# A change to a kernel

A Trainium2 kernel in Tile. Each change is traced through the code before it is run; then its result is given, and at the end why.

## The inputs

From the reference program:

~~~python
D_MODEL = 1024
BATCH = 1
SEQ = 2048
DEPTH = 1
DEC_BATCH = 8
DEC_SEQ = 4
PAST_LEN = 16384
PAGE_SIZE = 128
HGRN_HEADS = 8
HGRN_DK = 128
HGRN_DV = 128
HGRN_FDIM = HGRN_HEADS * HGRN_DK
HGRN_WIDTH = HGRN_HEADS * HGRN_DV
MLSTM_HEADS = 4
MLSTM_DH = 256
MLSTM_WIDTH = MLSTM_HEADS * MLSTM_DH
D_MIX = HGRN_WIDTH + MLSTM_WIDTH
CONV_WIDTH = 4
QKV_BLOCK = 4
CHUNK = 64
EPS = 1e-6
IN_SIZES = (HGRN_FDIM, HGRN_FDIM, HGRN_WIDTH, HGRN_WIDTH, MLSTM_WIDTH, MLSTM_WIDTH, MLSTM_WIDTH, MLSTM_HEADS, MLSTM_HEADS)
W_IN_COLS = sum(IN_SIZES)
SPLIT_IDX = tuple(int(s) for s in np.cumsum(IN_SIZES)[:-1])
FGATE_OFFSET = W_IN_COLS - MLSTM_HEADS
kernel_name = "hymba_hgrn2_mlstm_adaln_step"
F32 = jnp.float32
_first_inputs = setup_inputs
_narrow_inputs = setup_inputs
~~~

The reference program's inputs, by name, type and shape:

~~~text
x_prompt: float32 [1, 2048, 1024]
x_sample: float32 [8, 4, 1024]
c_prompt: float32 [1, 1024]
c_sample: float32 [8, 1024]
state_hgrn: float32 [1, 8, 8, 128, 128]
state_mlstm_C: float32 [1, 8, 4, 256, 256]
state_mlstm_n: float32 [1, 8, 4, 256]
state_mlstm_m: float32 [1, 8, 4]
state_mlstm_conv: float32 [1, 8, 3, 1024]
w_ada: float32 [1, 1024, 3072]
b_ada: float32 [1, 3072]
norm_g: float32 [1, 1024]
w_in: float32 [1, 1024, 7176]
b_in: float32 [1, 7176]
hgrn_lb_logits: float32 [2, 1024]
hgrn_norm_g: float32 [1, 1024]
mlstm_conv_w: float32 [1, 4, 1024]
mlstm_conv_b: float32 [1, 1024]
mlstm_wq: float32 [1, 256, 4, 4]
mlstm_wk: float32 [1, 256, 4, 4]
mlstm_wv: float32 [1, 256, 4, 4]
mlstm_norm_g: float32 [1, 1024]
mlstm_skip: float32 [1, 1024]
w_out: float32 [1, 2048, 1024]
final_g: float32 [1024]
~~~

## The kernel

This version passes the check below. Parts that the changes do not touch are left out, as marked.

~~~python
from collections import deque
from contextlib import ExitStack
import concourse.bass as bass
import concourse.tile as tile
from concourse import mybir
from concourse._compat import with_exitstack
F32 = mybir.dt.float32
F32R = mybir.dt.float32r
I32 = mybir.dt.int32
BF16 = mybir.dt.bfloat16
AF = mybir.ActivationFunctionType
ALU = mybir.AluOpType
PSUM = bass.MemoryType.PSUM
DRAM = bass.MemoryType.DRAM
P = 128
D = 1024
KD = D // P
NPR = 2048
NSEQ = 8
SLEN = 4
NSM = NSEQ * SLEN
SEG = 512
NSEG = NPR // SEG
CH = 128
HC = CH // 2
NCH = SEG // CH
SAMPLED = (2, 1, 0, 3)
HH = 8
HM = 4
DH = 256
EPS = 1e-6
NEG = -1.0e30
LB_MIN = 0.34
XMIN = -43.0
OQ, OF, OI, OZ, OMU, OMZ, OMO, OMI = (1024 * i for i in range(8))
UNITS = {"v": ("v", OI, 0, True), "f": ("f", OF, 0, False), "F": ("f", OF, 1, False), "q": ("q", OQ, 0, False),
         "Q": ("q", OQ, 1, False), "z": ("z", OZ, 0, False), "Z": ("z", OZ, 1, False), "u": ("mu", OMU, 0, False),
         "U": ("mu", OMU, 1, False), "m": ("mz", OMZ, 0, False), "M": ("mz", OMZ, 1, False), "o": ("mo", OMO, 0, True)}
ORDER = (("vfzqFQZuUmMo", "vfqFQzuUZmMo", "vfqFQzuUmMZo", "vfqFQzZuUmMo"),
# ... lines 40 to 42 left out
ACT_SET = "natural_log_exp_and_others"
def bcast_ap(ap, n):
    return bass.AP(tensor=ap.tensor, offset=ap.offset, ap=[[0, n]] + [list(x) for x in ap.ap])
@with_exitstack
def tile_hymba_step(ctx, tc, *args):
    nc = tc.nc
    fl = ctx.enter_context(tc.tile_pool(name="flag", bufs=1))
    flag = fl.tile([1, 1], I32, name="flag")
    hymba_step(tc, flag, False, *args)
    low = nc.values_load(flag[0:1, 0:1], min_val=0, max_val=1)
    with tc.If(low > 0):
        hymba_step(tc, None, True, *args)
@with_exitstack
def hymba_step(ctx, tc, flag, halved, x_prompt, x_sample, c_prompt, c_sample, state_hgrn, state_C, state_n, state_m,
# ... lines 57 to 66 left out
    outc = ctx.enter_context(tc.tile_pool(name="outc", bufs=1))
    dram = ctx.enter_context(tc.tile_pool(name="dram", bufs=1, space=DRAM))
    con = left.enter_context(tc.tile_pool(name="con", bufs=1))
    wk_p = left.enter_context(tc.tile_pool(name="work", bufs=1))
    ring = ctx.enter_context(tc.tile_pool(name="ring", bufs=1, side="right"))
    hpool = right.enter_context(tc.tile_pool(name="hpool", bufs=1, side="right"))
    psr = ctx.enter_context(tc.tile_pool(name="psr", bufs=8, space=PSUM))
    nc.scalar.preload_act_table_set(ACT_SET)
    def act(out, in_, func, bias=0.0, scale=1.0, accum=None):
        kw = {} if accum is None else {"accum_out": accum}
        nc.scalar.activation(out, in_, func, bias=bias, scale=scale, **kw)
    def sigmoid(out, in_, bias=0.0):
        act(out, in_, AF.Exp, scale=-1.0, bias=bias)
        act(out, out, AF.Ln, bias=1.0)
        act(out, out, AF.Exp, scale=-1.0)
    vec, pool, pe, sync = nc.vector, nc.gpsimd, nc.tensor, nc.sync
    def stack_k(t, src, scale=None):
        hi, lo = t[0:NSM], t[NSM:2 * NSM]
        if scale is None:
            vec.tensor_copy(hi, src)
            vec.tensor_tensor(lo, src, hi.bitcast(F32), op=ALU.subtract)
        else:
            vec.tensor_scalar(hi, src, scale, None, op0=ALU.mult)
            vec.scalar_tensor_tensor(lo, src, scale, hi.bitcast(F32), op0=ALU.mult, op1=ALU.subtract)
        act(t[2 * NSM:4 * NSM], t[0:2 * NSM], AF.Copy)
    def stack_v(t, src):
        act(t[0:NSM], src, AF.Copy)
        act(t[NSM:2 * NSM], src, AF.Copy)
        vec.tensor_tensor(t[2 * NSM:3 * NSM], src, t[0:NSM].bitcast(F32), op=ALU.subtract)
        vec.tensor_tensor(t[3 * NSM:4 * NSM], src, t[0:NSM].bitcast(F32), op=ALU.subtract)
    def pscale(out, in_, sc):
        pool.tensor_scalar(out, in_, sc, 0.0, op0=ALU.mult, op1=ALU.add)
    def ps_tile(nm="r"):
        return psr.tile([P, 512], F32, tag="r", name=nm)
    def M(nm, w=SEG + NSM, p=P):
        return wk_p.tile([p, w], F32, tag="M", name=nm, bufs=11)
    def Bt(nm, shape):
        return wk_p.tile(shape, F32, tag="B", name=nm, bufs=9)
    def S2(nm, shape, bufs=6):
        return wk_p.tile(shape, F32, tag="S", name=nm, bufs=bufs)
    def small(nm, shape, bufs=2, dt=F32):
        return wk_p.tile(shape, dt, tag=nm, name=nm, bufs=bufs)
    jp = wk_p.tile([P, P], I32, tag="S", name="jp", bufs=6)
    pool.iota(jp, pattern=[[1, P]], base=0, channel_multiplier=-1)
    ident = outc.tile([P, P], F32, name="ident")
    vec.tensor_scalar(ident, jp, 0.0, None, op0=ALU.is_equal)
    causal = con.tile([P, P], F32, name="causal")
    vec.tensor_scalar(causal, jp, 0.0, None, op0=ALU.is_ge)
    amask = con.tile([P, P], F32, name="amask")
    vec.tensor_scalar(amask, jp, 0.0, NEG, op0=ALU.is_lt, op1=ALU.mult)
    epsc = outc.tile([P, 1], F32, name="epsc")
    vec.memset(epsc, EPS)
    one0 = con.tile([P, 3], F32, name="one0")
    vec.memset(one0, 0.0)
    vec.memset(one0[:, 0:1], 1.0)
    onesm = con.tile([P, P], F32, name="onesm")
    vec.memset(onesm, 1.0 / P)
    def onehot(n, g, nm):
        a = S2(nm + "i", [P, n]).bitcast(I32)
        pool.iota(a, pattern=[[-g, n]], base=0, channel_multiplier=1)
        lo = S2(nm + "l", [P, n])
        hi = con.tile([P, n], F32, name=nm)
        vec.tensor_scalar(lo, a, 0.0, None, op0=ALU.is_ge)
        vec.tensor_scalar(hi, a, float(g - 1), None, op0=ALU.is_le)
        vec.tensor_tensor(hi, hi, lo, op=ALU.mult)
        return hi
    oh4 = onehot(32, 4, "oh4")
    ohx = con.tile([P, NSEQ], F32, name="ohx")
    vec.tensor_reduce(ohx, oh4.rearrange("p (r b) -> p b r", b=NSEQ), axis=mybir.AxisListType.X, op=ALU.add)
    sel = con.tile([P, 3, NSM], F32, name="sel")
    vec.tensor_reduce(sel[:, 2], ident.rearrange("p (g m) -> p m g", m=NSM), axis=mybir.AxisListType.X, op=ALU.add)
    quad = con.tile([P, 2], F32, name="quad")
# ... lines 139 to 144 left out
    causal_s = con.tile([NSM, NSEQ, SLEN], F32, name="causal_s")
    vec.tensor_tensor(causal_s, causal[:NSM, :NSM].rearrange("p (s t) -> p s t", t=SLEN),
                      oh4[:NSM, :NSEQ, None].to_broadcast([NSM, NSEQ, SLEN]), op=ALU.mult)
    amask_s = con.tile([NSM, NSM], F32, name="amask_s")
    vec.tensor_scalar(amask_s, causal_s.rearrange("p s t -> p (s t)"), -1.0, -NEG, op0=ALU.add, op1=ALU.mult)
    def reset_mask(t, step, eng):
        eng.memset(t, 1.0)
        eng.memset(t[:, :SEG].rearrange("p (c t) -> p c t", t=step)[:, :, 0:1], 0.0)
        eng.memset(t[:, SEG:].rearrange("p (c t) -> p c t", t=SLEN)[:, :, 0:1], 0.0)
    hmask = con.tile([P, SEG + NSM], BF16, name="hmask")
# ... lines 155 to 159 left out
    def raw_tile():
        return ring.tile([P, D], F32, tag="raw", name="raw", bufs=2 if halved else 3)
    def load_raw(src, c0):
        t = raw_tile().rearrange("p (k m) -> p k m", k=KD)
        sync.dma_start(t, src[:, c0:c0 + P].rearrange("(k p) m -> p k m", p=P))
        return t
    def split(raw, hi, lo, eng=pool):
        act(hi, raw, AF.Copy)
        eng.tensor_tensor(lo, raw, hi.bitcast(F32), op=ALU.subtract)
    class Unit:
        def __init__(self, c0, wide, src=w_in, kept=None, again=False):
            self.c0, self.wide, self.src, self.kept, self.again = c0, wide, src, kept, again
            self.raw = {}
        def load(self, j):
            if not self.again:
                self.raw[j] = load_raw(self.src, self.c0 + P * j)
        def alloc(self):
            if self.wide:
                self.half = [ring.tile([P, KD // 2, 2, 2 * P], F32R, tag="w8", name="wh8", bufs=4) for _ in range(2)]
                self.parts = [x.rearrange("p k a m -> p (k a m)") for x in self.half]
            else:
                t = ring.tile([P, 2, KD, P], F32R, tag="w8", name="w8", bufs=4)
                self.hi, self.lo = t[:, 0], t[:, 1]
                self.parts = [t.rearrange("p a k m -> p (a k m)")]
        def both(self, k):
            return self.half[k // 4][:, k % 4]
        def keep(self):
            if self.kept is not None and not self.again:
                for i, x in enumerate(self.parts):
                    sync.dma_start(self.kept[i], x.bitcast(F32))
        def split(self, j, eng):
            if self.again:
                sync.dma_start(self.parts[j].bitcast(F32), self.kept[j])
                return
            c = slice(P * j, P * j + P)
            raw, e = self.raw.pop(j), eng if self.src is w_in else vec
            if self.wide:
                for a, t in enumerate(self.half):
                    split(raw[:, 4 * a:4 * a + 4], t[:, :, 0, c], t[:, :, 1, c], e)
            else:
                split(raw, self.hi, self.lo, e)
    cols = con.tile([P, P], F32, name="cols")
# ... lines 202 to 205 left out
    vec.tensor_scalar(acol[:, KD:2 * KD], acol[:, KD:2 * KD], 1.0, None, op0=ALU.add)
    def C(nm, k):
        return cols[:, col[nm] + k:col[nm] + k + 1]
    def C8(nm):
        return cols[:, col[nm]:col[nm] + 8]
    NB = 1 + NSEQ
# ... lines 212 to 219 left out
    ML = 32 + NB + 1
    scs = con.tile([P, KD, ML], F32R, name="scs")
    def gate_prep():
        vec.tensor_copy(scs[:, :, :32], sct)
        vec.tensor_tensor(scs[:, :, 32:], sct[:, :, :NB + 1], scs[:, :, :NB + 1].bitcast(F32), op=ALU.subtract)
# ... lines 225 to 227 left out
    row_loads = []
    def load_rows(src, n, nm):
        nonlocal off
        row_loads.append((rows[off:off + n, :P], src))
        col[nm] = off
        off += n
# ... lines 234 to 246 left out
    lbw = con.tile([P, 6, KD], F32, name="lbw")
    lb, oml, noml = (con.tile([P, KD], F32, name=n) for n in ("lb", "oml", "noml"))
    def cols_prep():
        pt = ps_tile()
        pe.transpose(pt[:, :P], rows[:, :P], ident)
        vec.tensor_copy(cols, pt[:, :P])
# ... lines 253 to 267 left out
    def flag_prep():
        pt = ps_tile()
        pe.transpose(pt[:1, :P], lbw[:, 5, 0:1], ident)
        vec.tensor_reduce(lbw[0:1, 5, 1:2], pt[:1, :P], axis=mybir.AxisListType.X, op=ALU.min)
        vec.tensor_scalar(flag, lbw[0:1, 5, 1:2], LB_MIN, None, op0=ALU.is_lt)
        yield
    bdw = con.tile([P, 3, KD, 4], F32, name="bdw")
    def bd_fill(dst, n, k, eng):
        eng.tensor_tensor(dst.rearrange("p (g j) -> p g j", j=4), bdw[:, n, k, None, :].to_broadcast([P, 32, 4]),
                          oh4[:, :, None].to_broadcast([P, 32, 4]), op=ALU.mult)
    bdd = dram.tile([P, KD, 2, P], F32, name="bdd")
    gw = M("gw", KD * 36).rearrange("p (k m) -> p k m", k=KD)
    gst = con.tile([P, KD, 100], F32R, name="gst")
    vec.memset(gw, 0.0)
    gb = con.tile([36, 1], F32, name="gb")
# ... lines 283 to 286 left out
    W_T = SEG + NSM
    hhi = hpool.tile([P, KD, W_T + NSM], F32R, name="hhi")
    hlo = hpool.tile([P, KD, W_T + NSM], F32R, name="hlo")
    msh = con.tile([P, KD, 1 + NSEQ], F32, name="msh")
    msc = con.tile([P, KD, 1 + NSEQ], F32, name="msc")
    grow = dram.tile([1 + NSEQ, D], F32, name="grow")
    def x_tiles(s):
        res = [(x_prompt[0, s * SEG + c * CH:s * SEG + (c + 1) * CH], c * CH, CH) for c in range(NCH)]
        if s == 0:
            res.append((x_sample.rearrange("b t d -> (b t) d"), SEG, NSM))
        return res
    def x_load(s, c):
        src, t0, n = x_tiles(s)[c]
        xt = Bt("xt", [P, D])
        sync.dma_start(xt[:n], src)
        return xt, t0, n
    rstd = [con.tile([P, NCH + 1], F32, name=f"rstd{i}") for i in range(2)]
    def x_square(s, c, xt, n):
        ss = small("xss", [P, 2], 4)
        for g in range(2):
            junk = ps_tile("junk")
            act(junk[:n], xt[:n, 512 * g:512 * g + 512], AF.Square, accum=ss[:n, g:g + 1])
        vec.tensor_tensor(rstd[s % 2][:n, c:c + 1], ss[:n, 0:1], ss[:n, 1:2], op=ALU.add)
    def x_rstd(s, c=None, n=P):
        r = rstd[s % 2][:n, :NCH] if c is None else rstd[s % 2][:n, c:c + 1]
        act(r, r, AF.Ln, scale=1.0 / D, bias=epsc[:r.shape[0]])
        act(r, r, AF.Exp, scale=-0.5)
    def x_stats(s):
        for c in range(NCH):
            xt, t0, n = x_load(s, c)
            yield
            yield
            x_square(s, c, xt, n)
            yield
        x_rstd(s)
    def x_scale(s, c, xt, n):
        pscale(xt[:n], xt[:n], rstd[s % 2][:n, c:c + 1])
    def x_transpose(xt, n, g):
        ps = ps_tile("pxt")
        for q in range(4):
            k = 4 * g + q
            pe.transpose(ps[:, q * CH:q * CH + n], xt[:n, k * P:k * P + P], ident[:n, :n])
        return ps.rearrange("p (q t) -> p q t", q=4)[:, :, :n]
    def x_modulate(xt, t0, n, pss=None, eng=pool, mid=None):
        sts = []
        for g in range(2):
            ps = pss[g] if pss else x_transpose(xt, n, g)
            st = S2("hst", [P, 4, CH])
            for q in range(4):
                k = 4 * g + q
                if n == CH:
                    if g:
                        act(st[:, q], ps[:, q], AF.Identity, scale=msc[:, k, 0:1], bias=msh[:, k, 0:1])
                    else:
                        vec.tensor_scalar(st[:, q], ps[:, q], msc[:, k, 0:1], msh[:, k, 0:1],
                                          op0=ALU.mult, op1=ALU.add)
                else:
                    v = st[:, q, :n].rearrange("p (b t) -> p b t", t=SLEN)
                    vec.tensor_tensor(v, ps[:, q].rearrange("p (b t) -> p b t", t=SLEN),
                                      msc[:, k, 1:, None].to_broadcast([P, NSEQ, SLEN]), op=ALU.mult)
                    vec.tensor_tensor(v, v, msh[:, k, 1:, None].to_broadcast([P, NSEQ, SLEN]), op=ALU.add)
            sts.append((st[:, :, :n], slice(4 * g, 4 * g + 4)))
        if mid:
            mid()
        t = slice(t0, t0 + n)
        for g, (st, ks) in enumerate(sts):
            if g or eng is None:
                act(hhi[:, ks, t], st, AF.Copy)
            else:
                eng.tensor_copy(hhi[:, ks, t], st)
        for st, ks in sts:
            vec.tensor_tensor(hlo[:, ks, t], st, hhi[:, ks, t].bitcast(F32), op=ALU.subtract)
            if n < CH:
                vec.tensor_tensor(hhi[:, ks, W_T:], st, hhi[:, ks, t].bitcast(F32), op=ALU.subtract)
    def sampled(s, i):
        return i == SAMPLED[s]
    def width(smp):
        return W_T if smp else SEG
    def blocks(smp):
        return [(0, W_T // 2), (W_T // 2, W_T // 2)] if smp else [(0, SEG)]
    def toks(smp):
        return [(c, c * CH, CH) for c in range(NCH)] + ([(NCH, SEG, NSM)] if smp else [])
    def fill(junk, n):
        for _ in range(n):
            pe.matmul(junk[:, :P], ident, ident)
    def ada_load(k):
        t = ring.tile([P, 2 * D], F32, tag="w8", name="wada", bufs=4)
        sync.dma_start(t, w_ada[k * P:k * P + P, :2 * D])
        return t
    def ada_rows(step):
        junk, acc = ps_tile("fill"), ps_tile("pada")
        fill(junk, 10)
        w = {k: ada_load(k) for k in range(4)}
        for k in range(KD):
            step(k)
            t = w.pop(k)
            for q in range(4):
                pe.matmul(acc[32 * q:32 * q + 32], sct[:, k], t[:, 512 * q:512 * q + 512], start=(k == 0),
                          stop=(k == KD - 1), skip_group_check=True)
            fill(junk, 5 if k < KD - 1 else 3)
            if k + 4 < KD:
                w[k + 4] = ada_load(k + 4)
        return acc
    def ada_shift_scale(acc):
        r = Bt("arows", [P, 512])
        vec.tensor_copy(r, acc)
        ps = ps_tile("padt")
        for c in range(4):
            pe.transpose(ps[:, c * P:c * P + P], r[:, c * P:c * P + P], ident)
        v = ps.rearrange("p (c q b) -> p q c b", c=4, q=4)
        for x, dst in ((0, msh), (1, msc)):
            vec.tensor_tensor(dst.rearrange("p (g c) b -> p g c b", g=2), v[:, 2 * x:2 * x + 2, :, :NB],
                              acol[:, x * KD:x * KD + KD].rearrange("p (g c) -> p g c", g=2)[:, :, :, None]
                              .to_broadcast([P, 2, 4, NB]), op=ALU.add)
        vec.tensor_tensor(msc, msc, C8("norm_g")[:, :, None].to_broadcast([P, KD, NB]), op=ALU.mult)
    def ada_gate(g, u):
        Q = 2 * P
# ... lines 404 to 415 left out
    if halved:
        same = {n: onehot(P // n, n, f"same{n}") for n in (64, 32, 16, 8, 4, 2)}
        hE, hqE = (con.tile([P, SEG + NSM], F32, name=n) for n in ("hE", "hqE"))
    sdr = dram.tile([HH, P, P], F32, name="sdr")
    cdr = dram.tile([HM, P, 2, DH + 2], F32, name="cdr")
    def state():
        return small("Sc", [P, P], 3)
    def state_load(s, h):
        if not s:
            return None
        t = state()
        sync.dma_start(t, sdr[h])
        return t
    mcar = con.tile([HM, 1], F32, name="mcar")
    vec.memset(mcar, 0.0)
    mutail = con.tile([P, KD, 3], F32, name="mutail")
    vec.memset(mutail, 0.0)
    ctail = con.tile([P, KD, 3 + 3 * NSEQ], F32, name="ctail")
    nst = con.tile([P, NSEQ, HM, 2], F32, name="nst")
    chist = con.tile([P, KD, 3 * NSEQ], F32, name="chist")
    atm = [con.tile([P, NCH, CH], F32, name=f"atm{i}") for i in range(2)]
    for a in atm:
        vec.memset(a, 0.0)
    atms = [con.tile([NSM, NSM], F32, name=f"atms{i}") for i in range(2)]
    for a in atms:
        vec.memset(a, 0.0)
    ydr = [dram.tile([2 * D, SEG], F32, name=f"ydr{s}") for s in range(NSEG)]
    yds = dram.tile([2 * D, NSM], F32, name="yds")
    rdr = [dram.tile([HM, width(s == 0)], F32, name=f"rdr{s}") for s in range(NSEG)]
    zcs = con.tile([NSM, 4, HM], F32, name="zcs")
    zq = con.tile([P, 2, HM], F32, name="zq")
    decs = con.tile([P, HM, NSEQ], F32, name="decs")
    ddr = [dram.tile([HM, NCH + NSEQ], F32, name=f"ddr{s}") for s in range(NSEG)]
    def proj_ct(smp, u, evac):
        for b, (t0, n) in enumerate(blocks(smp)):
            ps = ps_tile("pct")
            i = 0
            for k in range(KD):
                for w, h in ((u.hi, hhi), (u.lo, hhi), (u.hi, hlo)):
                    pe.matmul(ps[:, :n], w[:, k, :], h[:, k, t0:t0 + n], start=(i == 0), stop=(i == 3 * KD - 1))
                    i += 1
                if k == 3 and len(blocks(smp)) == 1:
                    yield
            evac(ps, t0, n)
            yield
# ... lines 461 to 492 left out
    def drain(g=None):
        while rec and (g is None or g in rec):
            pump()
    def store(dst, src):
        stores.append((1, lambda: sync.dma_start(dst, src)))
    def v_masked(v4, vc):
        vx = wk_p.tile([P, NSEQ, P], F32R, tag="B", name="vexp", bufs=9)
        pool.tensor_tensor(vx, v4[:, None, vc].bitcast(F32).to_broadcast([P, NSEQ, P]),
                           ohx[:, :, None].to_broadcast([P, NSEQ, P]), op=ALU.mult)
        return vx
    def hgrn(s, h, d):
        smp = sampled(s, h // 2)
        W = width(smp)
# ... lines 506 to 508 left out
        S = state_load(s, h)
        tn, hq, (v, v4), vc = d["tn"], d["hq"], d["v"], d["vc"]
        G = M("G")
# ... lines 512 to 515 left out
        def decays():
            vec.tensor_tensor_scan(G[:, :W], hmask[:, :W], G[:, :W], 0.0, op0=ALU.mult, op1=ALU.add)
            vec.tensor_copy(mid, g4[:, :, 0, CH // 2 - 1:CH // 2])
            vec.tensor_tensor(g4[:, :, 0], g4[:, :, 0], mid.to_broadcast([P, NCH, CH // 2]), op=ALU.subtract)
            pool.tensor_scalar(tn[:, :W], tn[:, :W], noml[:, h:h + 1], oml[:, h:h + 1], op0=ALU.mult, op1=ALU.add)
# ... lines 521 to 532 left out
        def scaled():
            vec.tensor_tensor(beta[:, :NCH - 1], sm[:, 0:NCH - 1], sm[:, NCH + 1:2 * NCH], op=ALU.mult)
            vec.tensor_tensor(Ep[:, :W], hq[:, :W], Ep[:, :W], op=ALU.mult)
            vec.tensor_tensor(tn[:, :W], tn[:, :W], G[:, :W], op=ALU.mult)
# ... lines 537 to 570 left out
        R = [None] * NCH
        if not first:
            R[0] = small("R", [P, P], 4)
            pscale(R[0], S, sm[:, NCH:NCH + 1])
        for c in range(NCH):
            pc = pp[:, c * CH:c * CH + CH]
# ... lines 577 to 590 left out
        for c in range(NCH):
            t = slice(c * CH, c * CH + CH)
            pe.matmul(po[:, t], at[:, c], v[:, c, vc], start=True, stop=R[c] is None)
            if R[c] is not None:
                pe.matmul(po[:, t], qt[:, t], R[c], start=False, stop=True)
        ops = None
        if smp:
            ops = hgrn_sample(sq, v4[:, vc], as4)
            for g in range(2):
# ... lines 600 to 602 left out
                vec.tensor_tensor(sv, sv, pu.rearrange("p (s v) -> p s v", s=4), op=ALU.add)
            pool.tensor_tensor(S0, S0, sm[:, 2 * NCH:, None].to_broadcast([P, NSEQ, P]), op=ALU.mult)
            store(hgrn_s[0, :, h].rearrange("b k v -> k b v"), S0)
        yield from hgrn_out(s, h, po, ops)
    def hgrn_queries(S0, q):
        pq = ps_tile("pqs")
        for b in range(NSEQ):
            pe.matmul(pq[NSM * (b % 4):NSM * (b % 4) + NSM, P * (b // 4):P * (b // 4) + P], q[:, SEG:SEG + NSM], S0[:, b],
                      skip_group_check=True)
        sq = small("sqq", [P, 2, P], 1)
        act(sq, pq[:, :2 * P].rearrange("p (a v) -> p a v", a=2), AF.Copy)
        return sq
    def hgrn_sample(sq, v, a):
        pos = ps_tile("pos")
        pe.matmul(pos[:, :NSM], v, a, start=True, stop=False, skip_group_check=True)
        for g in range(2):
            pe.matmul(pos[:, :NSM], sq[:, g], sel[:, g], start=False, stop=(g == 1), skip_group_check=True)
        ops = small("ops", [P, NSM])
        act(ops, pos[:, :NSM], AF.Copy)
        return ops
    def halves(t, w):
        x = t.rearrange("p (b t) -> p b t", t=w)
        return x, x[:, :, w // 2 - 1:w // 2].to_broadcast(list(x.shape))
    def hgrn_halved(s, h, d):
        smp = sampled(s, h // 2)
        W = width(smp)
# ... lines 629 to 631 left out
        S = state_load(s, h)
        tn, hq, (v, v4), vc = d["tn"], d["hq"], d["v"], d["vc"]
        G = M("G")
# ... lines 635 to 640 left out
        for w in (128, 64, 32, 16, 8, 4, 2, 1):
            e = W if w <= SLEN else SEG
            if w > 1:
                x, ref = halves(G[:, :e], w)
                E = hE[:, :e].rearrange("p (b t) -> p b t", t=w)
                vec.tensor_tensor(E, x, ref, op=ALU.subtract)
                vec.scalar_tensor_tensor(hE[:, :e], hE[:, :e], -1.0, hE[:, :e], op0=ALU.mult, op1=ALU.min)
                act(hE[:, :e], hE[:, :e], AF.Exp)
# ... lines 649 to 657 left out
            for c in range(NCH):
# ... lines 659 to 663 left out
                else:
                    vec.copy_predicated(at[:, c].rearrange("p (g t) -> p g t", t=w),
                                        same[w].bitcast(I32)[:, :, None].to_broadcast([P, P // w, w]),
                                        pa[:, t].rearrange("p (g t) -> p g t", t=w))
            if smp and w <= SLEN:
                pss = ps_tile("pss")
                pe.matmul(pss[:NSM, :NSM], kw[:, SEG:], qw[:, SEG:])
# ... lines 671 to 688 left out
        for t0, n, w, o in ((0, SEG, CH, 0),) + (((SEG, NSM, SLEN, 2 * NCH),) if smp else ()):
# ... lines 690 to 692 left out
            vec.tensor_tensor(kd[:, t0:t0 + n].rearrange("p (b t) -> p b t", t=w),
                              end.to_broadcast([P, n // w, w]), x, op=ALU.subtract)
        act(kd[:, :W], kd[:, :W], AF.Exp)
        vec.tensor_tensor(kd[:, :W], tn[:, :W], kd[:, :W], op=ALU.mult)
# ... lines 697 to 714 left out
        R = [None] * NCH
# ... lines 716 to 730 left out
        for c in range(NCH):
            t = slice(c * CH, c * CH + CH)
            pe.matmul(po[:, t], at[:, c], v[:, c, vc], start=True, stop=R[c] is None)
            if R[c] is not None:
                pe.matmul(po[:, t], qg[:, t], R[c], start=False, stop=True)
        ops = None
# ... lines 737 to 746 left out
    def hgrn_out(s, h, po, ops):
        smp = ops is not None
        W = width(smp)
        on = M("on")
# ... lines 751 to 764 left out
        yield
        while ("z", h) not in hd:
            yield
        sz = hd.pop(("z", h))
# ... lines 769 to 778 left out
        def finish():
            vec.tensor_tensor(sz[:, :W], sz[:, :W], y[:, :W], op=ALU.mult)
            vec.scalar_tensor_tensor(y[:, :SEG], pn, C("hg", h), sz[:, :SEG], op0=ALU.mult, op1=ALU.mult)
            if smp:
                vec.scalar_tensor_tensor(ops, ops, C("hg", h), sq, op0=ALU.mult, op1=ALU.mult)
                vec.tensor_tensor(y[:, SEG:W], ops, sz[:, SEG:W], op=ALU.mult)
            y_store(s, h, y, W)
# ... lines 786 to 788 left out
    def y_store(s, k, y, W):
        r = slice(k * P, k * P + P)
        store(ydr[s][r, :], y[:, :SEG])
        if W > SEG:
            store(yds[r, :], y[:, SEG:W])
    def gates(s):
        smp = s == 0
        W = width(smp)
        g = {}
        iy, xf, lf, mmask = M("gi"), M("gf"), M("glf"), M("gmask")
        reset_mask(mmask[:HM], CH, pool)
        for t0, n in blocks(smp):
            ps = ps_tile("pg")
# ... lines 802 to 813 left out
        yield
        vec.scalar_tensor_tensor(l4, x4, 0.0, l4, op0=ALU.min, op1=ALU.subtract)
        b = xf
        b4 = b[:HM, :W]
# ... lines 818 to 846 left out
        Z = M("gZ")
        pool.memset(Z, 0.0)
        m4 = mt[:HM, :W]
        vec.tensor_tensor(Z[0:4, :W], i4, b4, op=ALU.subtract)
        vec.tensor_scalar(Z[96:100, :W], m4, -1.0, None, op0=ALU.mult)
        vec.tensor_tensor(m4, b4, m4, op=ALU.subtract)
        r = mt
        yield
# ... lines 855 to 894 left out
        if smp:
# ... lines 896 to 900 left out
            vec.tensor_copy(decs, dec[:, :, NCH:])
        gd[s] = (zc, dec)
        yield
    gd = {}
    def conv(s, i, j, d):
        smp = sampled(s, i)
        W = width(smp)
# ... lines 908 to 935 left out
    def mlstm_prep(s, i, d):
        smp = sampled(s, i)
        W = width(smp)
        mu, xc = d["mu"], d["xc"]
        bm = small("bm", [P, 2, 2, P], 1)
        sync.dma_start(bm, bdd[:, 2 * i:2 * i + 2])
        zc, dec = gd[s]
        d["Cc"] = small("Cc", [P, 2, DH + 2], 1)
        if s:
# ... lines 945 to 951 left out
        vx = d["vx"] = [wk_p.tile([P, NCH, DH + 2], F32R, tag="B", name=f"vx{a}", bufs=9) for a in range(2)]
        for a in range(2):
            vec.tensor_copy(vx[a][:, :, DH:], one0[:, None, a:a + 2].to_broadcast([P, NCH, 2]))
        for c2 in range(0, NCH, 2):
# ... lines 956 to 961 left out
            act(hi, ps.rearrange("p (c v) -> p c v", c=2), AF.Copy)
            vec.tensor_tensor(lo, ps.rearrange("p (c v) -> p c v", c=2), hi.bitcast(F32), op=ALU.subtract)
        if smp:
            ps = ps_tile("pv")
# ... lines 966 to 979 left out
        dv = dm[:, :SEG].rearrange("p (c t) -> p c t", t=CH)
        pool.tensor_tensor(dv, dv, amask[:, None, :].to_broadcast([P, NCH, CH]), op=ALU.add)
        for c in range(NCH):
            act(dm[:, c * CH:c * CH + CH], dm[:, c * CH:c * CH + CH], AF.Exp, bias=zc[:, c, 0, i:i + 1])
# ... lines 984 to 987 left out
    def mlstm(s, i, d):
        last, smp = s == NSEG - 1, sampled(s, i)
        W = width(smp)
        while s not in gd:
            yield
        zc, dec = gd[s]
        yield from mlstm_prep(s, i, d)
        xc, vx, q, dm, Cc = d["xc"], d["vx"], d["q"], d["dm"], d["Cc"]
        num = Bt("num", [P, NCH, DH + 1])
        first = s == 0
        def head(c):
# ... lines 999 to 1007 left out
            vec.tensor_tensor(dm[:, t], ps[:, :CH], dm[:, t], op=ALU.mult)
            carry = not (first and c == 0)
            ch = small("Ch", [P, 2, 2, DH + 2], 1, F32R) if carry else None
            if carry:
# ... lines 1012 to 1014 left out
            vec.scalar_tensor_tensor(xw[:, 1], ps[:, CH:CH + 2 * P], wc, xw[:, 0].bitcast(F32), op0=ALU.mult,
                                     op1=ALU.subtract)
            if carry:
                vec.tensor_tensor(ch[:, 1], Cc, ch[:, 0].bitcast(F32), op=ALU.subtract)
            vec.tensor_tensor(st[:, 1], dm[:, t], st[:, 0].bitcast(F32), op=ALU.subtract)
            if not carry:
                return st, xw, None, None
            qs = small("qs", [P, 2, 2, CH], 2, F32R)
            act(qs[:, 0], q[:, :, t], AF.Copy)
            vec.tensor_tensor(qs[:, 1], q[:, :, t], qs[:, 0].bitcast(F32), op=ALU.subtract)
            return st, xw, qs, ch
        def mm3(out, a, b, c):
            for q, (x, y) in enumerate(((0, 0), (1, 0), (0, 1))):
                pe.matmul(out[:, :DH + 2], a[:, x], b[y][:, c], start=(q == 0), stop=(q == 2))
# ... lines 1029 to 1031 left out
        for c in range(NCH):
# ... lines 1033 to 1035 left out
            mm3(p1, st, vx, c)
            inter = not (first and c == 0)
            if inter:
                p2 = ps_tile("p2")
                for j in range(2):
                    for n, (x, y) in enumerate(((0, 0), (1, 0), (0, 1))):
                        pe.matmul(p2[:, :DH + 2], qs[:, x, j], ch[:, y, j], start=(j == 0 and n == 0),
                                  stop=(j == 1 and n == 2))
            pcs = []
            for j in range(2):
# ... lines 1046 to 1069 left out
        else:
            store(cdr[i], Cc)
        while "tho" not in d:
            yield
        while "szm_ready" not in d:
            yield
        yield from mlstm_out(s, i, d, num, nums)
# ... lines 1077 to 1086 left out
        def cs_load(b):
            if 4 <= b < first:
                cs = raw_tile().rearrange("p (j v) -> p j v", j=2)[:, :, :DH + 1]
            else:
                cs = S2("cs", [P, 2, DH + 1])
            cst[b] = cs
            sync.dma_start(cs[:, :, :DH], state_C[0, b, i].rearrange("(j p) v -> p j v", p=P))
            vec.tensor_copy(cs[:, :, DH], nst[:, b, i])
        def cs_store(b):
            cs = cst.pop(b)
            sync.dma_start(C_s[0, b, i].rearrange("(j p) v -> p j v", p=P), cs[:, :, :DH])
        def kx_make(b):
            kx = small("kx", [P, DH], 2, F32R)
            vec.tensor_scalar(kx, ks.bitcast(F32), ohx[:, b:b + 1], None, op0=ALU.mult)
            return kx
# ... lines 1102 to 1160 left out
    def mlstm_final_state(i, Cc):
        bd = S2("bdf", [P, 2, P])
        for j in range(2):
            bd_fill(bd[:, j], 1, 2 * i + j, pool)
        yield
        co = S2("co", [P, 2, DH + 1])
# ... lines 1167 to 1173 left out
    def mlstm_out(s, i, d, num, nums):
        last, smp = s == NSEG - 1, sampled(s, i)
        W = width(smp)
        zc, _ = gd[s]
        xc, szm, (tho, ths) = d["xc"], d["szm"], d["tho"]
        sets = [(num, P, NCH, tho, zc[:, :NCH, 3, i])]
        if smp:
            sets.append((nums, NSM, 1, ths[:NSM, None, :], zcs[:, 3, i:i + 1]))
        for nm, n, nch, og, floor in sets:
            f = small("fin", [P, 4, NCH], 3)
            den, rh, ss, kap = (f[:n, a, :nch] for a in range(4))
            dcol = nm[:n, :, DH]
            vec.scalar_tensor_tensor(den, dcol, -1.0, dcol, op0=ALU.mult, op1=ALU.max)
            vec.tensor_tensor(den, den, floor, op=ALU.max)
            vec.reciprocal(rh, den)
            g = nm[:n, :, :DH]
            vec.tensor_tensor(g, og, g, op=ALU.mult)
            junk = small("st", [P, DH], 2)
            for c in range(nch):
                act(junk[:n], nm[:n, c, :DH], AF.Square, scale=f[:n, 1, c:c + 1], accum=f[:n, 2, c:c + 1])
            act(ss, ss, AF.Ln, scale=1.0 / DH, bias=epsc[:n])
            act(ss, ss, AF.Exp, scale=-0.5)
            def scale(nm=nm, n=n, nch=nch, f=f):
                vec.tensor_tensor(f[:n, 3, :nch], f[:n, 2, :nch], f[:n, 1, :nch], op=ALU.mult)
                for c in range(nch):
                    pscale(nm[:n, c, :DH], nm[:n, c, :DH], f[:n, 3, c:c + 1])
            late.append(scale)
        yield
        yield
        yield
        for j in range(2):
            k = 2 * i + j
            parts = []
            ph = ps_tile("ph")
            for c in range(NCH):
                pe.transpose(ph[:, c * CH:c * CH + CH], num[:, c, j * P:j * P + P], ident)
            parts.append((ph, 0, SEG))
            if smp:
                ph = ps_tile("ph")
                pe.transpose(ph[:, :NSM], nums[:, 0, j * P:j * P + P], ident[:NSM, :NSM])
                parts.append((ph, SEG, NSM))
            xs = M("xs")
            e = M("e")
            sigmoid(e[:, :W], szm[:, j, :W])
            pscale(xs[:, :W], xc[:, j, :W], C("sk", k))
            def finish(j=j, k=k, parts=parts, xs=xs, e=e):
                for p_, t0, n in parts:
                    vec.scalar_tensor_tensor(xs[:, t0:t0 + n], p_[:, :n], C("mg", k), xs[:, t0:t0 + n],
                                             op0=ALU.mult, op1=ALU.add)
                vec.tensor_tensor(szm[:, j, :W], szm[:, j, :W], e[:, :W], op=ALU.mult)
                vec.tensor_tensor(xs[:, :W], xs[:, :W], szm[:, j, :W], op=ALU.mult)
                y_store(s, KD + k, xs, W)
# ... lines 1226 to 1228 left out
    def group_units(i, order):
        for a in order:
            kind, o, j, wide = UNITS[a]
            n = i if wide else 2 * i + j
            yield kind, n, o + (2 * n if wide else n) * P, wide
    kept = {}
    def keep_for(c0, wide):
        if c0 not in kept:
            kept[c0] = [dram.tile([P, 2 * D], F32, name=f"wdr{c0}_{i}") for i in range(2 if wide else 1)]
        return kept[c0]
# ... lines 1239 to 1251 left out
    def bias_load(u):
        while u < len(units) and units[u][1] not in ("v", "mo"):
            u += 1
        if u < len(units):
            c0 = (OI if units[u][1] == "v" else OMO) + 2 * units[u][2] * P
            bias[u] = small("bb", [P, 2 * P], 1)
            sync.dma_start(bias[u], bcast_ap(b_in[0, c0:c0 + 2 * P], P))
    KO = 2 * D // P
    KA, NH = 4, 3
    class OutUnit:
        wide = False
        def __init__(self, k):
            self.k = k
        def load(self, j):
            self.raw = raw_tile()
            sync.dma_start(self.raw, w_out[self.k * P:self.k * P + P, :])
        def alloc(self):
            t = ring.tile([P, 2, D], F32R, tag="w8", name="wo8", bufs=4)
            self.hi, self.lo = t[:, 0], t[:, 1]
        def split(self, j, eng):
            split(self.raw, self.hi, self.lo, eng)
    units += [(NSEG, "out", k, OutUnit(k)) for k in range(KA)]
    nload = [0]
# ... lines 1275 to 1278 left out
    def cost(u):
        return 2 if units[u][3].wide else 1
    def stream(u, n=1, eng=pool):
        while n and npiece[0] < len(pieces):
            v, j = pieces[npiece[0]]
            if sum(cost(x) for x in range(u, v + 1)) > 4:
                break
            load_pieces(npiece[0])
            unit = units[v][3]
            if j == 0:
                unit.alloc()
            unit.split(j, eng)
            npiece[0] += 1
            n -= 1
        load_pieces(npiece[0] + 1)
    def load_pieces(p):
        while nload[0] <= min(p, len(pieces) - 1):
            v, j = pieces[nload[0]]
            units[v][3].load(j)
            nload[0] += 1
    def stream_unit(u, eng=pool):
        while npiece[0] < len(pieces) and pieces[npiece[0]][0] <= u:
            stream(u, eng=eng)
    hd = {}
    md = {}
    def ct_evac(t, fn, bias, scale):
        def evac(ps, t0, w):
            act(t[:, t0:t0 + w], ps[:, :w], fn, bias=bias, scale=scale)
        return evac
    def ct_bias(t, bias):
        def evac(ps, t0, w):
            vec.tensor_scalar(t[:, t0:t0 + w], ps[:, :w], bias, XMIN, op0=ALU.add, op1=ALU.max)
        return evac
    def run_unit(u, steps=1, after=None):
        s, kind, n, unit = units[u]
        smp = kind != "gate" and sampled(s, n if kind in ("v", "mo") else n // 2)
        if kind == "f":
            t = M("tn")
# ... lines 1317 to 1336 left out
            def evac(ps, t0, w):
                e = min(t0 + w, SEG)
                act(t[:, j, 3 + t0:3 + e], ps[:, :e - t0], AF.Identity, bias=C("bmu", n))
                if t0 + w > SEG:
                    act(t[:, j, 3 + SEG:].rearrange("p (q t) -> p q t", t=3 + SLEN)[:, :, 3:],
                        ps[:, e - t0:w].rearrange("p (q t) -> p q t", t=SLEN), AF.Identity, bias=C("bmu", n))
# ... lines 1343 to 1349 left out
            def evac(ps, c, w):
                if c < NCH:
                    vec.tensor_tensor(t[:, c], ps[:, :2 * P], bb, op=ALU.add)
                    vec.tensor_tensor(t[:, c], t[:, c], ps[:, 2 * P:], op=ALU.add)
                else:
                    vec.tensor_tensor(ts[:NSM], ps[:NSM, :2 * P], bb[:NSM], op=ALU.add)
                    vec.tensor_tensor(ts[:NSM], ts[:NSM], ps[NSM:2 * NSM, :2 * P], op=ALU.add)
# ... lines 1357 to 1359 left out
        for k_, _ in enumerate(g):
            stream(u)
            if after is not None:
                after(k_)
            pump(steps)
# ... lines 1365 to 1371 left out
        elif kind == "v":
            hd["v", n] = t, None
            if ts is not None:
                v4 = small("v4", [P, 2 * P], 1, F32R)
                stack_v(v4, ts[:NSM])
                hd["v", n] = t, v4
        elif kind == "z":
            hd["z", n] = t
        elif kind == "mu" and n % 2 == 0:
            rec.append(conv(s, n // 2, 0, md[s, n // 2]))
        elif kind == "mu" and n % 2 == 1:
            i = n // 2
            if mrec[0] is not None:
                drain(mrec[0])
            mrec[0] = mlstm(s, i, md[s, i])
            rec.append(mrec[0])
        elif kind == "mz" and n % 2 == 1:
            md[s, n // 2]["szm_ready"] = True
        elif kind == "mo":
            rec.append(mo_sigmoid(s, n, t, ts))
    def mo_sigmoid(s, n, t, ts):
        for m in [t[:, 0:2], t[:, 2:4]] + ([ts[:NSM]] if ts is not None else []):
            vec.tensor_scalar(m, m, XMIN, None, op0=ALU.max)
            sigmoid(m, m)
            yield
        md.setdefault((s, n), {})["tho"] = (t, ts)
    mrec = [None]
    def bd_prep():
        act(gst[:, :, :36], gw, AF.Copy)
        act(gst[:, :, 36:64], gw[:, :, 4:32], AF.Copy)
        vec.tensor_tensor(gst[:, :, 64:], gw, gst[:, :, :36].bitcast(F32), op=ALU.subtract)
        vec.tensor_scalar(bdw[:, 1], bdw[:, 1], DH ** -0.5, None, op0=ALU.mult)
        bt = {}
        for k in range(KD + 2):
            if k >= 2:
                ps = ps_tile("pb")
                pe.matmul(ps[:, :P], bt[k - 2][:, 2], bt[k - 2][:, 3])
                if k % 4 == 2:
                    bo = Bt("bo", [P, 4, 2, P])
                bd_fill(bo[:, (k - 2) % 4, 0], 2, k - 2, pool)
                vec.tensor_copy(bo[:, (k - 2) % 4, 1], ps[:, :P])
                if k % 4 == 1:
                    store(bdd[:, k - 5:k - 1], bo)
            if 1 <= k <= KD:
                t = bt[k - 1]
                ps = ps_tile("pb")
                pe.transpose(ps[:, :P], t[:, 0], ident)
                pe.transpose(ps[:, P:2 * P], t[:, 1], ident)
                vec.tensor_copy(t[:, 2:4], ps[:, :2 * P].rearrange("p (a b) -> p a b", a=2))
            if k < KD:
                t = bt[k] = S2("bt", [P, 4, P])
                bd_fill(t[:, 0], 0, k, pool)
                bd_fill(t[:, 1], 1, k, pool)
            yield
            yield
            yield
    x0 = []
    def x_norm(c):
        x_square(0, c, x0[c][0], x0[c][2])
        x_rstd(0, c)
        x_scale(0, c, x0[c][0], x0[c][2])
    pre = []
    def ada_step(k):
        if k < 4:
            for d in row_loads[4 * k:4 * k + 4]:
                sync.dma_start(*d)
        if k == 2:
            x_norm(0)
        if k == 3:
            gate_prep()
        if k == 4:
            pre.extend(x_transpose(x0[0][0], CH, g) for g in range(2))
        if k == KD - 1:
            cols_prep()
    x0.append(x_load(0, 0))
    acc = ada_rows(ada_step)
    assert len(row_loads) <= 16
    load_pieces(1)
    for c in range(1, NCH):
        x0.append(x_load(0, c))
    ada_shift_scale(acc)
    class Lazy:
        def tensor_tensor(self, *a, **k):
            late.append(lambda: vec.tensor_tensor(*a, **k))
    def flush():
        while late:
            late.popleft()()
    stream(0, 2, eng=Lazy())
    fill(ps_tile("fill"), 10)
    x_modulate(*x0[0], pss=pre, eng=None, mid=flush)
    x_norm(1)
    x_modulate(*x0[1], eng=None)
    x_norm(2)
    x_norm(3)
    def after_first(k_):
        if k_ < 2:
            x_modulate(*x0[k_ + 2], eng=None)
    def sample_prep():
        xt, t0, n = x_load(0, NCH)
        ct = Bt("ct", [P, D])
        sync.dma_start(ct[:3 * NSEQ], state_conv[0].rearrange("b r d -> (b r) d"))
        nt = M("nt")
        sync.dma_start(nt[:2 * HM * NSEQ, :P], state_n[0].rearrange("b h (j p) -> (b h j) p", p=P))
        yield
        yield
        x_square(0, NCH, xt, n)
        yield
        x_rstd(0, NCH, NSM)
        x_scale(0, NCH, xt, n)
        yield
        yield
        yield
        x_modulate(xt, t0, n)
        yield
        ps = ps_tile("pch")
        for k in range(KD):
            pe.transpose(ps[:, k * 3 * NSEQ:(k + 1) * 3 * NSEQ], ct[:3 * NSEQ, k * P:k * P + P],
# ... lines 1489 to 1494 left out
    def final_rows():
        while len(md) < HM * NSEG or "q" not in md[NSEG - 1, HM - 1] or not any("sampled" in md[NSEG - 1, i] for i in range(HM)):
            yield
        ps = ps_tile("pns")
# ... lines 1499 to 1515 left out
    def y_head_load(i):
        s, t0, n = tiles[i]
        yh[i] = M("yr", KA * CH).rearrange("p (k t) -> p k t", k=KA)
        sync.dma_start(yh[i], ydr[s][:KA * P, t0:t0 + n].rearrange("(k p) t -> p k t", p=P))
    def y_head_split(i):
        r = yh[i]
        y = yh[i] = wk_p.tile([P, KA, 2 * CH], F32R, tag="B", name="yh", bufs=9)
        act(y[:, :, :CH], r, AF.Copy)
        vec.tensor_tensor(y[:, :, CH:], r, y[:, :, :CH].bitcast(F32), op=ALU.subtract)
    bias_load(0)
    for s in range(NSEG):
# ... lines 1527 to 1529 left out
        def x_next(c):
            nxt[c] = x_load(s + 1, c)
        def x_now(c):
            x_scale(s + 1, c, nxt[c][0], nxt[c][2])
        def after_last(k_):
            if k_ + 2 < NCH:
                x_next(k_ + 2)
            if k_ < NCH:
                x_modulate(*nxt.pop(k_))
            if k_ + 2 < NCH:
                x_now(k_ + 2)
        for j in range(per):
            u = base + j
            if j == per - 2 and not last:
                x_next(0)
                x_next(1)
            if j == per - 1 and not last:
                x_now(0)
                x_now(1)
            if j == (5 if s == 0 else 1 if last else 2):
                g = gates(s)
                next(g)
                rec.append(g)
            if s == 0 and j == 0:
                for d in const_loads:
                    sync.dma_start(*d)
            if s == 0 and j == 1:
                lb_prep()
                rec.append(bd_prep())
                rec.append(sample_prep())
            if j == 34 and not last:
                rec.append(x_stats(s + 1))
            if last:
# ... lines 1563 to 1567 left out
                if 0 <= o - 1 < NH:
                    y_head_split(o - 1)
            run_unit(u, 1, after_first if u == 0 else after_last if j == per - 1 and not last else None)
    stream_unit(len(units) - 1)
    right.close()
    opa = ctx.enter_context(tc.tile_pool(name="opa", bufs=1, side="right"))
    wo = [(x[3].hi, x[3].lo) for x in units[start[NSEG]:]]
    yt = {}
    def y_load(i):
        s, t0, n = tiles[i]
        yt[i] = []
        for k0, k1 in ((KA if i < NH else 0, KD), (KD, KO)):
            r = raw_tile().rearrange("p (k t) -> p k t", k=KD)[:, :k1 - k0, :n]
            src = ydr[s][k0 * P:k1 * P, t0:t0 + n] if n == CH else yds[k0 * P:k1 * P, :]
            sync.dma_start(r, src.rearrange("(k p) t -> p k t", p=P))
            yt[i].append((k0, k1, r))
    def y_split(i):
        n = tiles[i][2]
        y = opa.tile([P, KO, 2 * CH], F32R, tag="y", name="y", bufs=2)
        for k0, k1, r in yt[i]:
            act(y[:, k0:k1, :n], r, AF.Copy)
            vec.tensor_tensor(y[:, k0:k1, n:2 * n], r, y[:, k0:k1, :n].bitcast(F32), op=ALU.subtract)
        yt[i] = y
    def x_out(i):
        s, t0, n = tiles[i]
        xt = op.tile([P, D], F32, tag="xo", name="xo", bufs=2)
        if n == CH:
            sync.dma_start(xt, x_prompt[0, s * SEG + t0:s * SEG + t0 + CH])
        else:
            sync.dma_start(xt[:n], x_sample.rearrange("b t d -> (b t) d"))
        return xt
    def out_mm(i, k, acc, gs=(0, 1)):
        n = tiles[i][2]
        wh, wl = wo[k]
        y = (yh if i < NH and k < KA else yt)[i]
        hi, lo, both = y[:, k, :n], y[:, k, n:2 * n], y[:, k, :2 * n]
        mm = ((hi, wh), (lo, wh), (hi, wl)) if n == CH else ((both, wh), (both, wl))
        for g in gs:
            for q, (a, b) in enumerate(mm):
                pe.matmul(acc[g][:n if n == CH else 2 * n], a, b[:, 512 * g:512 * g + 512],
                          start=(k == 0 and q == 0), stop=(k == KO - 1 and q == len(mm) - 1))
    def out_acc():
        return [ps_tile("pout"), ps_tile("pout")]
# ... lines 1611 to 1615 left out
            out_mm(i, k, accs[i])
            pump()
        if i == 0:
            y_split(0)
            y_load(1)
    y_split(1)
    def wo_load(k):
        r = raw_tile()
        sync.dma_start(r, w_out[k * P:k * P + P, :])
        return r
    raws = {k: wo_load(k) for k in range(KA, KA + 2)}
    drain()
    while stores:
        stores.popleft()[1]()
    left.close()
    op = ctx.enter_context(tc.tile_pool(name="op", bufs=1))
    op.tile([P, 8], F32, name="oppad")
    for k in range(KA, KO):
        if k + 2 < KO:
            raws[k + 2] = wo_load(k + 2)
        h = op.tile([P, D], F32R, name=f"wh{k}")
        l = op.tile([P, D], F32R, name=f"wl{k}")
        r = raws.pop(k)
        act(h, r, AF.Copy)
        (pool if k % 3 == 2 else vec).tensor_tensor(l, r, h.bitcast(F32), op=ALU.subtract)
        wo.append((h, l))
        out_mm(0, k, accs[0])
        if k < 2 * KA:
            out_mm(1, k, accs[1])
        elif k >= 3 * KA:
            out_mm(1, k - KA, accs[1])
        if k == KO - 2:
            y_load(2)
    fg = op.tile([P, D], F32, name="fg")
    sync.dma_start(fg, bcast_ap(final_g, P))
    gt = op.tile([P, D], F32, name="gate")
    sync.dma_start(gt, bcast_ap(grow[0], P))
    for k in range(KO - KA, KO):
        out_mm(1, k, accs[1])
    y_split(2)
    done = None
    for i, (s, t0, n) in enumerate(tiles):
        if n == CH:
            dst = y_prompt[0, s * SEG + t0:s * SEG + t0 + CH]
        else:
            dst = y_sample.rearrange("b t d -> (b t) d")
            for b in range(NSEQ):
                sync.dma_start(gt[b * SLEN:(b + 1) * SLEN], bcast_ap(grow[1 + b], SLEN))
        if 2 <= i < len(tiles) - 1:
            y_load(i + 1)
            y_split(i + 1)
        xt = x_out(i)
        if done is not None:
            sync.dma_start(*done)
        if i < 2:
# ... lines 1671 to 1680 left out
        o = op.tile([P, D], F32, tag="oo", name="oo", bufs=2)
        ss = op.tile([P, 4], F32, tag="oss", name="oss", bufs=2)
# ... lines 1683 to 1698 left out
_INS = ['x_prompt', 'x_sample', 'c_prompt', 'c_sample', 'state_hgrn', 'state_mlstm_C', 'state_mlstm_n',
# ... lines 1700 to 1702 left out
_OUTS = [((1, 2048, 1024), 'float32'), ((8, 4, 1024), 'float32'), ((1, 1, 8, 128, 128), 'float32'),
# ... lines 1704 to 1706 left out
def kernel(**inputs):
# ... lines 1708 to 1714 left out
    for name in _INS:
        a = _np.ascontiguousarray(inputs[name])
        arrays[f"in_{name}_dram"] = a
        args.append(nc.dram_tensor(f"in_{name}_dram", a.shape, _mybir.dt.from_np(a.dtype), kind="ExternalInput").ap())
    for i, (shape, dtype) in enumerate(_OUTS):
        dt = _mybir.dt.from_np(_np.dtype(dtype))
        args.append(nc.dram_tensor(f"out_{i}_dram", shape, dt, kind="ExternalOutput").ap())
# ... lines 1722 to 1726 left out
~~~

## The check

Each version is built for the chip and then run in the instruction-level simulator with its race detector on. The run must end, and the outputs must be finite and agree with the reference within bounds. A version can fail by a data race, a semaphore race, a deadlock, NaN or inf, wrong values, a read of memory that it has not written, or a refusal by the build. The simulator fills memory that was never written with NaN and refuses most reads of bytes that still belong to an earlier tile. Tile gives a tile its slot at its first write; tiles of one tag take their slots in the order in which the code first writes them, while other ready work may be reordered; a deadlock over slots is found when the kernel is built.

## Change 1, to the kernel above

~~~diff
--- before.py
+++ after.py
@@ -1196,7 +1196,10 @@
             def scale(nm=nm, n=n, nch=nch, f=f):
                 vec.tensor_tensor(f[:n, 3, :nch], f[:n, 2, :nch], f[:n, 1, :nch], op=ALU.mult)
                 for c in range(nch):
-                    pscale(nm[:n, c, :DH], nm[:n, c, :DH], f[:n, 3, c:c + 1])
+                    if c % 2:
+                        pscale(nm[:n, c, :DH], nm[:n, c, :DH], f[:n, 3, c:c + 1])
+                    else:
+                        vec.tensor_scalar(nm[:n, c, :DH], nm[:n, c, :DH], f[:n, 3, c:c + 1], None, op0=ALU.mult)
             late.append(scale)
         yield
         yield
@@ -1403,6 +1406,8 @@
         vec.tensor_scalar(bdw[:, 1], bdw[:, 1], DH ** -0.5, None, op0=ALU.mult)
         bt = {}
         for k in range(KD + 2):
+            while k == 4 and 0 not in gd:
+                yield
             if k >= 2:
                 ps = ps_tile("pb")
                 pe.matmul(ps[:, :P], bt[k - 2][:, 2], bt[k - 2][:, 3])
@@ -1435,19 +1440,21 @@
         if k < 4:
             for d in row_loads[4 * k:4 * k + 4]:
                 sync.dma_start(*d)
-        if k == 2:
-            x_norm(0)
+        if k == 0:
+            x0.append(x_load(0, 1))
+        if k in (2, 4):
+            x_norm(k // 2 - 1)
         if k == 3:
             gate_prep()
         if k == 4:
             pre.extend(x_transpose(x0[0][0], CH, g) for g in range(2))
-        if k == KD - 1:
+        if k == 5:
             cols_prep()
     x0.append(x_load(0, 0))
     acc = ada_rows(ada_step)
     assert len(row_loads) <= 16
     load_pieces(1)
-    for c in range(1, NCH):
+    for c in range(2, NCH):
         x0.append(x_load(0, c))
     ada_shift_scale(acc)
     class Lazy:
@@ -1456,12 +1463,12 @@
     def flush():
         while late:
             late.popleft()()
-    stream(0, 2, eng=Lazy())
+    stream(0)
+    stream(0, eng=Lazy())
     fill(ps_tile("fill"), 10)
     x_modulate(*x0[0], pss=pre, eng=None, mid=flush)
-    x_norm(1)
+    x_norm(2)
     x_modulate(*x0[1], eng=None)
-    x_norm(2)
     x_norm(3)
     def after_first(k_):
         if k_ < 2:
@@ -1637,7 +1644,7 @@
         l = op.tile([P, D], F32R, name=f"wl{k}")
         r = raws.pop(k)
         act(h, r, AF.Copy)
-        (pool if k % 3 == 2 else vec).tensor_tensor(l, r, h.bitcast(F32), op=ALU.subtract)
+        vec.tensor_tensor(l, r, h.bitcast(F32), op=ALU.subtract)
         wo.append((h, l))
         out_mm(0, k, accs[0])
         if k < 2 * KA:
~~~

### Trace

1. Hunks in order.
 - `scale` in `mlstm_out`: even `c` moves from `pscale` on GpSimd to `vec.tensor_scalar`. It touches `num` (tag B), `nums` and `f`.
 - `bd_prep`: at `k == 4` it yields until `0 in gd`. While paused it holds `bo` (tag B) and `bt[2]`, `bt[3]` (tag S), and it delays the stores to `bdd`.
 - `ada_step`: `x_load(0, 1)` moves to k=0, `x_norm(1)` to k=4 and `cols_prep` to k=5. Tags B and xss, PSUM tag r, and `rstd[0]` column 1 are touched.
 - The later x loads become `range(2, NCH)`.
 - `stream(0, 2, eng=Lazy())` becomes one piece on GpSimd and one lazy piece. `x_norm(2)` takes the old place of `x_norm(1)`.
 - Tail: `l = r - h` is always on VectorE.

2. `scale`. Is the VectorE form legal? Input and output are the SBUF tile `nm[:n, c, :DH]`, and the scalar is a [n,1] fp32 column. `stack_k` already has the form with `None` as second scalar. The result equals multiply then add 0.0. For prompt tiles c=0,2 go to VectorE and c=1,3 to GpSimd. For the sampled tile nch=1, so c=0 is on VectorE. The column `f[:n, 3]` is written by the preceding `vec.tensor_tensor`. That is a same-engine read-after-write through a pointer scalar, which the Trainium skill's Vector engine page says needs a semaphore. The access is an ordinary tile access outside any critical section, so its dependency is tracked and a wait is generated. The slices of different `c` are disjoint, and the transposes follow in code order. Closed.

3. Preamble indices. `x0.append(x_load(0, 0))` runs before `ada_rows`, and `step(0)` then appends tile 1. After `ada_rows`, tiles 2 and 3 are appended, so x0 = [0,1,2,3]. `x_norm(k // 2 - 1)` gives 0 at k=2 and 1 at k=4. Norms 2 and 3 follow later. Each chunk is normalised exactly once, and `x_modulate(*x0[1])` comes after norm 1. `after_first` uses x0[2] and x0[3], both scaled. B tiles live there are x0, x1, arows, x2 and x3, which is 5 of 9. xss has 4 buffers and each is read immediately. Closed.

4. PSUM tag r in `ada_rows`, 8 slots. Tiles in order are fill, pada, junk×2 (k=2), junk×2 (k=4), pxt×2 (k=4) and the `cols_prep` tile (k=5), nine in all. The old order reached seven. Could the ninth need the fill tile's slot, which is used until k=7? Junk tiles are done after their Square, and slots come from a free pool. Live at k=5 are fill, pada and two pxt, so four slots are free. The passing code also keeps `accs` alive while `pump()` and `drain()` take many r tiles, which a strict rotation could not serve. No deadlock.

5. `cols_prep` at k=5. It transposes `rows`. The loads `row_loads[4*k:4*k+4]` for k=0..3 cover 16 entries, and `assert len(row_loads) <= 16` bounds them. All rows are therefore requested before k=5. The first printed consumer of `cols` afterwards is `ada_shift_scale`, still later. `ident` exists. Closed.

6. `stream` calls. Unit 0 is "v", wide, cost 2, with pieces j=0 and 1. The first call allocates `half`, pops raw 0 and subtracts on GpSimd from SBUF operands. The second call does not allocate again (`j == 0` is false), and its lazy subtract goes to `late`. `mid=flush` in the first `x_modulate` issues it before `run_unit(0)`. Both pieces write disjoint columns `c`. The extra prefetch follows `load_pieces(npiece[0] + 1)`, bounded by three raw buffers. After the first call, pieces 0 to 2 are loaded and piece 0 has already been consumed. The second call then loads piece 3, whose predecessor in the slot is piece 0, read by ScalarE and GpSimd. With the old call, `load_pieces(npiece[0] + 1)` ran only after both pieces were split, so piece 3 came behind piece 1's deferred subtract. Now, at the end of the first call, npiece=1 and index 2 is loaded into a third slot. At the end of the second, index 3 takes piece 0's slot. Neither waits on something issued behind itself. Closed.

7. Tail subtraction: raw, `h` and `l` are SBUF tiles of [P, D]. Only the engine changes. Closed.

8. `bd_prep` pause: can it starve? `gd[0]` is set by `gates(0)`, appended at j=5. That generator needs `gst`, which is written before bd_prep's first yield and so long before k=4. No printed line of `gates` waits on `bdd`. The loop yields, so both advance and the Python loop ends.

9. Does the pause move a write of `bdd` behind its read? `mlstm_prep` issues `sync.dma_start(bm, bdd[:, 2 * i:2 * i + 2])` once `s in gd`. The store of blocks 0..3 comes at k=5 (`k % 4 == 1`), three yields after k=4, and passes through `stores`. Suppose every pump advances each generator once. Unpumped-wide units give two pumps each, since `proj_ct` yields twice. bd_prep enters at j=1, so k=4 is at pump 13 (j=7) and k=5 at pump 16 (j=8). mlstm(0,0) is appended after unit U, j=8, so its first step is pump 17. gates starts at pump 9. If gates finishes by pump 12, the pause never takes effect. If it finishes later, k=5 moves to 17 or beyond and the load could be traced before the store, giving an unwritten DRAM read.

10. The deciding counts are left out: `pump`, most of the yields of `gates`, and any extra pumps in `run_unit`. Printed yields of `gates` are three: one consumed by `next(g)` or shortly after, one after `r = mt`, and the last after `gd[s]`. On printed yields alone gd[0] is set by about pump 10, before pump 13. The hidden lines may add yields or pumps. The fault is possible but not shown.

11. Held slots in the pause: `bo` in tag B and two `bt` in tag S. Live B near j=7 includes v, bo and mu, below 9. S has six, two of them held. No printed line fills either tag before gd[0] exists.

12. Weighing. The riskiest new access is the `bm` load from `bdd` against the delayed store. It is closed on the printed count, where `gd[0]` precedes k=4, but hidden yields could reopen it as a read of unwritten DRAM. The other hunks close firmly. The forecast is a pass with moderate confidence.

Verdict before the run: it passes the check (chance of passing: 60 in 100).

### Result

The version produced NaN or inf.

~~~text
NonfiniteError: bdd_153 has 65536 nan elements, 100%
~~~

## Trying a fix

Step 9 found this fault: the pause in `bd_prep` puts the first store of `bdd` behind the `bm` load. That load covers `[P, 2, 2, P]`, which is 65536 elements, and 100% of them are NaN. The pause must follow the k=5 store.

~~~diff
--- before.py
+++ after.py
@@ -1407,5 +1407,5 @@
         bt = {}
         for k in range(KD + 2):
-            while k == 4 and 0 not in gd:
+            while k == 6 and 0 not in gd:
                 yield
             if k >= 2:
~~~

Blocks 0 to 3 return to the schedule of the passing kernel, which serves `mlstm(0, 0)` and `mlstm(0, 1)`. Blocks 4 to 7 follow twelve yields after the pause, likely well before the third head reads them. The pause now holds only `bt[4]` and `bt[5]`, two of six S slots, and no unfinished `bo`. The remaining risk is the left-out `pump` and a second fault in the preamble hunks. Chance of passing: 88 in 100.

The patched version passed the check.

The run confirms that the load of `bm` finds its blocks written; it was not run on a chip. The patch cures the order, but gives up the early pause, and no run tested another hunk alone. "The pause must follow the k=5 store" is too strong: a wait in `mlstm` for the queued store would also do. "twelve yields after the pause" is false: k=6, 7 and 8 give nine before the k=9 store. That store of blocks 4 to 7 still stands behind the pause. The patch adds no wait to the load of head 2, and the left-out `pump` helps decide which of the two is emitted first, so for those blocks the text rests on the run that passed.

## Why change 1 failed

Dependencies follow the accesses in the order in which the code emits them, so nothing makes a read wait for a store emitted later. `store` only queues its DMA, and `mlstm` waits on the same event as the pause, `while s not in gd`. Before the change, no wait on `gates` stood in `bd_prep`, so blocks 0 to 3 were stored whatever `gates` did. A chip (not run) would load whatever the DRAM held, so its values would be wrong too.

The trace in hindsight. Steps 9 and 10 found the fault and then dropped it. Step 10 sets `gd[0]` at "about pump 10" by counting only the printed yields of `gates`, and step 12 rests its forecast on that count, though both say that left-out yields could overturn it.

The printed code showed how little room there was. By step 9's own count, k=5 falls on pump 16 and head 0's `mlstm` starts at pump 17. A pause that takes effect also ties producer and consumer to the same event, with three yields and a queue on the producer's side only. Step 8 asked only whether the loops end. The patched version leaves the stores of blocks 0 to 3 outside the pause, so the yields of `gates` no longer decide when those are written.

Step 6 has a false sentence. With three raw buffers piece 3 takes piece 0's slot, so in the old call its load is emitted before `flush` and waits for piece 0's deferred subtract, not piece 1's. In the new code piece 0's subtract is issued at once, so the conclusion stands for three buffers. The step leaves out `bufs=2 if halved`: there piece 3 takes piece 1's slot, whose subtract is still in `late`, so "Neither waits on something issued behind itself" is false for that copy of the kernel. The old call has the same order there, and the patched version, which keeps that hunk, passed.

To carry over. When a change makes a generator that writes a buffer wait for an event, check that no reader of the buffer can be emitted before the write. Where the reader waits for the same event, count the yields and queued stores left on the writer's side after release; where it does not wait for the write or the event, the delay alone can let it pass the write.
